# A change to a kernel

A Trainium2 kernel in raw Bass. Each change is traced through the code before it is run; then its result is given, and at the end why.

## The inputs

From the reference program:

~~~python
D_MODEL = 1024
BATCH = 1
SEQ = 512
DEPTH = 2
GDN_HEADS = 4
GDN_DK = 128
GDN_DV = 128
GDN_CONV = 4
GDN_CHUNK = 64
RWKV_HEADS = 8
RWKV_N = 64
RWKV_DECAY_LORA = 64
RWKV_AAA_LORA = 64
RWKV_GATE_LORA = 128
RWKV_LN_EPS = 64e-5
NSA_HEADS = 16
NSA_GROUPS = 2
NSA_HD = 64
CMP_LEN = 32
CMP_STRIDE = 16
CMP_HIDDEN = 256
SEL_BLOCK = 64
SEL_TOPN = 16
WINDOW = 512
NSA_QBLOCK = 64
ROPE_THETA = 500000.0
ROPE_DIM = NSA_HD // 4
D_FF = 4 * D_MODEL
NORM_EPS = 1e-6
GDN_QK_W = GDN_HEADS * GDN_DK
GDN_V_W = GDN_HEADS * GDN_DV
GDN_CONV_W = 2 * GDN_QK_W + GDN_V_W
GDN_W = GDN_CONV_W + GDN_V_W + 2 * GDN_HEADS
RWKV_W = RWKV_HEADS * RWKV_N
RWKV_IN_W = 3 * RWKV_W + RWKV_DECAY_LORA + RWKV_AAA_LORA + RWKV_GATE_LORA
AB_IN_W = GDN_W + RWKV_IN_W
AB_OUT_W = GDN_V_W + RWKV_W
NSA_KV_W = NSA_GROUPS * NSA_HD
NSA_IN_W = NSA_HEADS * NSA_HD + 6 * NSA_KV_W + 3 * NSA_HEADS
NSA_OUT_W = NSA_HEADS * NSA_HD
N_EVEN = (DEPTH + 1) // 2
N_ODD = DEPTH // 2
~~~

The reference program's inputs, by name, type and shape:

~~~text
x: float32 [1, 512, 1024]
positions: int32 [1, 512]
norm_mix_pre: float32 [2, 1024]
norm_mix_post: float32 [2, 1024]
norm_ffn_pre: float32 [2, 1024]
norm_ffn_post: float32 [2, 1024]
w_ffn_up: float32 [2, 1024, 4096]
w_ffn_down: float32 [2, 4096, 1024]
ab_w_in: float32 [1, 1024, 3848]
ab_w_out: float32 [1, 1024, 1024]
gdn_conv: float32 [1, 4, 1536]
gdn_a_log: float32 [1, 4]
gdn_dt_bias: float32 [1, 4]
gdn_norm: float32 [1, 128]
rwkv_mu: float32 [1, 1792]
rwkv_w0: float32 [1, 512]
rwkv_w2: float32 [1, 64, 512]
rwkv_a0: float32 [1, 512]
rwkv_a2: float32 [1, 64, 512]
rwkv_g2: float32 [1, 128, 512]
rwkv_k_k: float32 [1, 512]
rwkv_k_a: float32 [1, 512]
rwkv_r_k: float32 [1, 8, 64]
rwkv_ln_w: float32 [1, 512]
rwkv_ln_b: float32 [1, 512]
nsa_w_in: float32 [1, 1024, 1840]
nsa_w_out: float32 [1, 1024, 1024]
nsa_pe_k: float32 [1, 32, 64]
nsa_w1_k: float32 [1, 2048, 256]
nsa_w2_k: float32 [1, 256, 64]
nsa_pe_v: float32 [1, 32, 64]
nsa_w1_v: float32 [1, 2048, 256]
nsa_w2_v: float32 [1, 256, 64]
~~~

## The kernel

This version passes the check below. Parts that the changes do not touch are left out, as marked.

~~~python
from contextlib import ExitStack
import numpy as np
import concourse.bass as bass
from concourse import mybir
F32 = mybir.dt.float32
F32R = mybir.dt.float32r
I32 = mybir.dt.int32
ALU = mybir.AluOpType
ACT = mybir.ActivationFunctionType
AX = mybir.AxisListType
P = 128
T = 512
NT = T // P
D = 1024
KD = D // P
FF = 4096
NF = FF // P
RING = 4
GH, RH = 4, 8
RP = RH // 2
PAD = 4
# ... lines 22 to 29 left out
N_IN0 = 31
C_OUT0 = 32
# ... lines 32 to 46 left out
C_OFF, C_N = columns(CONST_PARTS)
# ... lines 48 to 55 left out
        lo, hi = C_OFF[name]
# ... lines 57 to 82 left out
        self.e, self.sem, self.base, self.n = eng, sem, 0, 0
    def link(self, ins):
        ins.then_inc(self.sem, 1)
        self.n += 1
        self.e.wait_ge(self.sem, self.base + self.n)
    def sig(self, ins, sem, value):
        ins.then_inc(sem, 1)
        self.e.wait_ge(sem, value)
# ... lines 91 to 98 left out
def program(nc, wstream, x, pos, params, consts, rows, out):
    with ExitStack() as ctx:
        sems = {}
        def sem(name):
            if name not in sems:
                sems[name] = ctx.enter_context(nc.semaphore(name))
            return sems[name]
        def sb(name, shape, dt=F32, c=ctx):
            return c.enter_context(nc.sbuf_tensor(name, shape, dt))
        bank = [ctx.enter_context(nc.psum_tensor(f"bank{i}", [P, 512], F32)) for i in range(8)]
        ring = sb("ring", [P, RING, D])
        con = sb("con", [P, C_N])
        par = sb("par", [P, P_N])
        xres = sb("xres", [P, NT, D])
        early = ExitStack()
        nrh = sb("nrh", [8, T], F32R, c=early)
        nrl = sb("nrl", [8, T], F32R, c=early)
        early.close()
        rowbuf = sb("rowbuf", [P, D])
        spare = sb("spare", [P, 1])
        spare_act = sb("spare_act", [P, 1])
# ... lines 120 to 122 left out
        def PR(name):
            return par[:, P_OFF[name][0]:P_OFF[name][1]]
        ident, ones, incl, bones = C("ident"), C("ones"), C("incl"), C("bones")
        eps = C("eps")[:, 0:1]
        ln_eps = C("eps")[:, 1:2]
        x_d = x.rearrange("(i p) d -> p i d", p=P)
        out_d = out.rearrange("(i p) d -> p i d", p=P)
        def dense(c, tag):
            return [sb(f"{n}{tag}", [P, k, w], F32R, c=c) for n, k, w in
# ... lines 132 to 147 stand in the diff
        l0p = ExitStack()
        D0 = dense(l0p, "0")
        baT = sb("baT", [2 * GH, T], c=l0p)
# ... lines 151 to 184 stand in the diff
        mh = ExitStack()
        hh = sb("hh", [P, HF, T], F32R, c=mh)
        hl = sb("hl", [P, HF, T], F32R, c=mh)
        mh.close()
        wh_o, wl_o = (sb(n, [P, RING, D], F32R, c=ml) for n in ("wh_o", "wl_o"))
        sb("rest", [P, 2 * HF * T - 2 * RING * D], c=ml)
# ... lines 191 to 201 stand in the diff
            eng.wait_ge(sem("stage_done"), 4 * n)
# ... lines 203 to 210 left out
        def stream(sp):
# ... lines 212 to 217 left out
            sp.dma_start(par[:, 0:P_EARLY], params[:, 0:P_EARLY]).then_inc(sem("par_early"), 16)
            load(2)
            sp.dma_start(par[:, P_EARLY:], params[:, P_EARLY:]).then_inc(sem("par_loaded"), 16)
            sp.dma_start(con[:, C_EARLY:], consts[:, C_EARLY:]).then_inc(sem("con_loaded"), 16)
            load(3)
            first = C_OUT0 // RING - 1
            def refill(it, c, base):
                sp.wait_ge(sem("w_lo"), it * RING + (base + c + 1))
                sp.dma_start(slot(c), wstream[bass.ds(it * RING + (base + RING + c), 1)].rearrange("a p d -> (a p) d")).then_inc(slot_sems[c], 16)
# ... lines 227 to 233 stand in the diff
        def split_hi(a, dn, c, it=0, per=0, reused=True):
            a.e.wait_ge(slot_sems[c % RING], it * (16 * per // RING) + 16 * (c // RING + 1))
            if reused:
                a.e.wait_ge(sem("w_used"), it * per + c + 1)
            a.sig(a.e.activation(dn[2][:, c % RING, :], slot(c), ACT.Copy), sem("w_hi"), it * per + c + 1)
        def used(eng, c, it=0, per=0):
            eng.wait_ge(sem("w_used"), it * per + (c + 1 + RING))
        def split_lo(v, dn, c, it=0, per=0):
            v.e.wait_ge(sem("w_hi"), it * per + c + 1)
            v.sig(v.e.tensor_tensor(dn[3][:, c % RING, :], slot(c), dn[2][:, c % RING, :].bitcast(F32), ALU.subtract), sem("w_lo"), it * per + c + 1)
# ... lines 244 to 255 left out
                ins.then_inc(sem("turned"), 1)
        def turned(dn, i, h):
            v = (slice(None), slice(4 * h, 4 * h + 4), slice(i * P, (i + 1) * P))
            return dn[0][v], dn[1][v], bank[2 * i + h][:, :].rearrange("p (k t) -> p k t", k=4)
        def norm_act(a, dn, ut):
            def high(i):
                a.e.wait_ge(sem("turned"), i + 1)
                for h in range(2):
                    hi, _, src = turned(dn, i, h)
                    a.sig(a.e.activation(hi, src, ACT.Copy), sem("high_done"), 2 * i + h + 1)
            for i in range(NT):
                if i >= 2:
                    a.e.wait_ge(sem("turned"), i - 1)
# ... lines 269 to 274 left out
        def norm_dve(v, dn, ut, row):
            def low(i):
                for h in range(2):
                    hi, lo, src = turned(dn, i, h)
                    v.e.wait_ge(sem("high_done"), 2 * i + h + 1)
# ... lines 280 to 289 left out
        def pre_in(act, c, row):
            act.dma_start(row[:, :], rows[5 + c:6 + c, :].to_broadcast([P, D])).then_inc(sem("pre_loaded"), 16)
        def row_in(act, r):
            act.dma_start(rowbuf[:, :], rows[r:r + 1, :].to_broadcast([P, D])).then_inc(sem("row_loaded"), 16)
# ... lines 294 to 359 left out
        Z_BANK = (3, 0, 1, 2)
# ... lines 361 to 373 left out
                    ins.then_inc(sem("turned"), 1)
# ... lines 375 to 383 left out
                    e.wait_ge(sem("turned"), 2 * i + h + 1)
                    e.activation(hi, src, ACT.Copy).then_inc(sem("high_done"), 1)
# ... lines 386 to 408 left out
                    e.wait_ge(sem("high_done"), 2 * i + h + 1)
# ... lines 410 to 446 left out
            def squares(j):
                pe.wait_ge(sem("sq_done"), j + 1)
                window = C("rows2")[:, 15 - 2 * j:23 - 2 * j] if j < 4 else C("row")[:, 19 - j:27 - j]
                pe.matmul(bank[6 if j < 4 else 7][0:8, :], window, sq[:, j % 2, :], start=(j in (0, 4)), stop=(j in (3, 11))).then_inc(sem("ss_ready"), 1)
            def spread_norm(j):
                if j in (0, 4):
                    pe.wait_ge(sem("inv_norm"), 1 if j == 0 else 2)
                if j == 0:
                    pe.wait_ge(sem("by_pool"), 1)
# ... lines 456 to 458 left out
                    pe.wait_ge(sem("normed"), j - 1)
                elif j == 4:
                    pe.wait_ge(sem("normed"), 4)
                    pe.wait_ge(sem("bonus_sb"), 1)
                elif j >= 8:
                    pe.wait_ge(sem("normed"), j - 3)
# ... lines 465 to 467 left out
            def bonuses():
                pe.wait_ge(sem("rk_done"), 4)
                for i in range(NT):
                    for b in range(4):
                        ins = pe.matmul(bank[4][:, i * RH + 2 * b:i * RH + 2 * b + 2], rk[:, b, i * P:(i + 1) * P], bones[:, 0:P:64],
                                        start=True, stop=True)
                ins.then_inc(sem("bonus_ready"), 1)
# ... lines 475 to 518 left out
        def proj0_dve(v):
# ... lines 520 to 563 left out
                e.wait_ge(sem("sq_done"), b + 1)
# ... lines 565 to 569 left out
                e.wait_ge(sem("root"), n)
                e.reciprocal(nr[:, :], nr[:, :]).then_inc(sem("nr_done"), 1)
            def inverse_lo(n):
                e.wait_ge(sem("nr_hi"), n)
                e.tensor_tensor(nrl[:, :], nr[:, :], nrh[:, :].bitcast(F32), ALU.subtract).then_inc(sem("inv_norm"), 1)
# ... lines 575 to 578 left out
                    v.sig(e.tensor_tensor(kkT[:, j, :], kkT[:, j, :], n, ALU.mult), sem("normed"), j + 1)
                    e.scalar_tensor_tensor(aT[:, j, :], kkT[:, j, :], -1.0, aT[:, j, :], ALU.mult, ALU.mult)
                elif j < 8:
                    e.scalar_tensor_tensor(F(j - 4), F(j - 4), float(P) ** -0.5, n, ALU.mult, ALU.mult).then_inc(sem("normed"), 1)
                else:
                    e.tensor_tensor(F(j - 4), F(j - 4), n, ALU.mult).then_inc(sem("normed"), 1)
# ... lines 585 to 619 left out
            for c in range(NTB + 2, N_IN0):
                split_lo(v, D0, c)
                if c == NTB + 2:
# ... lines 623 to 631 stand in the diff
            e.tensor_copy(spread[:, 4:12, :], ident[:, 0:8].unsqueeze(2).to_broadcast([P, 8, P])).then_inc(sem("by_pool"), 1)
            for j, p in enumerate(MIXED):
# ... lines 634 to 636 left out
                    e.wait_ge(sem("shifted"), j - 1)
                e.tensor_tensor(tmpd[:, j % 2, :], fT[:, b, PAD - 1:PAD - 1 + T], F(b), ALU.subtract).then_inc(sem("diff"), 1)
        def proj0_act(a):
            e = a.e
            def square(j, src):
                if j >= 2:
                    e.wait_ge(sem("ss_ready"), j - 1)
                e.activation(sq[:, j % 2, :], src, ACT.Square).then_inc(sem("sq_done"), 1)
# ... lines 645 to 648 left out
            def a_gate():
                for b in range(4):
                    e.wait_ge(sem("a_ready"), b + 1)
                    e.activation(aT[:, b, :], bank[4 + b][:, :], ACT.Sigmoid, bias=PR("a0")[:, b:b + 1]).then_inc(sem("a_done"), 1)
# ... lines 653 to 668 left out
            def root(n):
                e.wait_ge(sem("ss_ready"), 4 if n == 1 else 12)
                if n == 2:
                    e.wait_ge(sem("inv_norm"), 1)
                e.activation(nr[:, :], bank[6 if n == 1 else 7][0:8, :], ACT.Sqrt, bias=eps[0:8]).then_inc(sem("root"), 1)
            def root_hi(n):
                e.wait_ge(sem("nr_done"), n)
                if n == 2:
                    e.wait_ge(sem("spread"), 4)
                e.activation(nrh[:, :], nr[:, :], ACT.Copy).then_inc(sem("nr_hi"), 1)
# ... lines 679 to 681 left out
            for p in range(NTB):
# ... lines 683 to 710 left out
                if SLOT[p] is None:
                    e.activation(baT[:, :], bank[p % 4][0:8, :], ACT.Copy).then_inc(sem("fT_in"), 1)
                else:
# ... lines 714 to 722 stand in the diff
            return slice(n * P, (n + 1) * P)
        def b4(i):
            return bank[i][:, :].rearrange("p (h c) -> p h c", h=4)
# ... lines 726 to 741 left out
        def event(n, lv, gr):
# ... lines 743 to 750 stand in the diff
                    e.wait_ge(sem("gbc_ready"), n)
                e.tensor_copy(gB[:, :, :], gs[:, n, 0, :].unsqueeze(2).to_broadcast([P, GH, P])).then_inc(sem("gB_in"), 1)
# ... lines 753 to 756 left out
            def level_a(n, lv):
                for part, (lo, hi) in enumerate(((0, 2), (2, 3), (3, 6))):
                    if lv == 1 and part == 0:
                        e.wait_ge(sem("qk_masked"), 2 * n + 2)
                    elif lv == 1:
                        e.wait_ge(sem("sc_sb"), RH * n + (2 if part == 1 else RH))
                    if lv > 2 or n:
                        e.wait_ge(sem("x_ready"), event(n, lv - 2, part // 2))
                    src = Ds[:, n % 2] if part == 0 else SC[n % 2][:, 2 * lo - 4:2 * hi - 4, 0:P]
                    dst = Ac[:, lv % 2, lo:hi, :].rearrange("p a c -> p (a c)")
                    e.tensor_copy(as_half(dst, lv), half_of(src, lv, 1)).then_inc(sem("ac_in"), 1)
            gates(0)
            decays(0)
            for k in range(NT):
# ... lines 771 to 782 stand in the diff
                    ins = pe.transpose(bank[dst][:, q * P:(q + 1) * P], src(q), ident)
                ins.then_inc(sem("pre_turned"), 1)
            def gates(n):
                pe.wait_ge(sem("gB_in"), n + 1)
                if n:
                    pe.wait_ge(sem("vrt_sb"), n)
# ... lines 789 to 817 left out
            def scores(n, p):
# ... lines 819 to 821 left out
                if p < 2:
# ... lines 823 to 828 stand in the diff
                        lhs = aT[r, p, tok(n)] if a == 0 else fT[r, KRB + p, tcol(n)]
# ... lines 830 to 833 left out
            def turn_nb(n):
                pe.wait_ge(sem("sc_sb"), RH * n + 7)
# ... lines 836 to 866 left out
                        pe.wait_ge(sem("o_done" if g else "s_done"), n)
# ... lines 868 to 879 left out
            def turn_t(n):
                for g in range(3):
                    pe.wait_ge(sem("t_sb"), even(n, LEVELS - 1, min(g, 1)))
# ... lines 883 to 888 stand in the diff
                pe.wait_ge(sem("vrt_sb"), min(m + 2, NT))
# ... lines 890 to 918 left out
                if not last:
                    for h in range(GH):
                        ins = pe.matmul(bank[3][:, h * P:(h + 1) * P], lws[:, m, h * P:(h + 1) * P], VN[:, h, :], start=True, stop=True)
# ... lines 922 to 927 stand in the diff
                pe.wait_ge(sem("ub_sb"), m + 1)
                if m:
                    for p in range(RP):
# ... lines 931 to 936 left out
                ins.then_inc(sem("yr_ready"), 1)
                if not last:
                    for h in range(RH):
                        p, r = h // 2, slice(64 * (h % 2), 64 * (h % 2) + 64)
                        dst = bank[6][r, 64 * p:64 * p + 64]
# ... lines 942 to 947 stand in the diff
# ... lines 948 to 955 left out
            for k in range(NT):
# ... lines 957 to 961 left out
                if ahead:
# ... lines 963 to 968 stand in the diff
# ... lines 969 to 975 left out
# ... lines 976 to 981 stand in the diff
# ... lines 982 to 992 left out
# ... lines 993 to 1000 stand in the diff
                    e.wait_ge(sem("cum_ready"), 2 * n + c + 1)
                    e.activation(exq[:, 2 * c:2 * c + 2, :], two, ACT.Exp)
                    e.activation(exn[:, 2 * c:2 * c + 2, :], two[:, :, P:2 * P], ACT.Exp, scale=-1.0)
# ... lines 1004 to 1024 left out
                e.activation(fT[:, VRB:VRB + 4, tcol(n)], b4(6), ACT.Copy).then_inc(sem("vrt_sb"), 1)
            def level_u(n, lv):
                for g in range(2):
                    e.wait_ge(sem("t_sb"), even(n, lv - 1, g))
                    src = half_of(trio(Ti, g).rearrange("p a b c -> p (a b) c"), lv, 1)
                    e.activation(as_half(trio(Tc, g).rearrange("p a c -> p (a c)"), lv), src, ACT.Copy).then_inc(sem("tc_sb"), 1)
                for g in range(2):
                    e.wait_ge(sem("u_turned"), event(n, lv, g))
                    e.activation(trio(U, g), b4(3 + g)[:, 0:3, :], ACT.Copy).then_inc(sem("u_sb"), 1)
# ... lines 1034 to 1058 left out
            for k in range(NT):
# ... lines 1060 to 1066 left out
                level_u(k, 2)
# ... lines 1068 to 1083 stand in the diff
            same = C("same").rearrange("p (l c) -> p l c", l=LEVELS - 1)
# ... lines 1085 to 1113 left out
            def level_x(n, lv):
                for g in range(2):
                    e.wait_ge(sem("x_ready"), event(n, lv, g))
                    m = same[:, lv - 1, :].unsqueeze(1).to_broadcast([P, 3, 64])
                    e.tensor_tensor(trio(Xb, g), bank[g][:, 0:192].rearrange("p (a c) -> p a c", a=3), m, ALU.mult).then_inc(sem("x_sb"), 1)
            def level_t(n, lv):
                for g in range(2):
                    e.wait_ge(sem("y_ready"), event(n, lv, g))
                    for q in range(2):
# ... lines 1123 to 1128 stand in the diff
                    vt = fT[:, VB + h, tcol(m)]
                    ins = e.scalar_tensor_tensor(vt, b4(3)[:, h, :], gcol(m, 2, h), vt, ALU.mult, ALU.add)
                ins.then_inc(sem("vv_done"), 1)
            def recur(m):
                last = m == NT - 1
# ... lines 1134 to 1143 left out
                if m:
                    e.wait_ge(sem("o1_sb"), m)
                    e.tensor_tensor(o, b4(4), o, ALU.subtract).then_inc(sem("o_done"), 1)
# ... lines 1147 to 1153 stand in the diff
                    e.wait_ge(sem("p_ready"), m + 1)
# ... lines 1155 to 1171 left out
            for k in range(NT):
# ... lines 1173 to 1184 left out
                if ahead:
# ... lines 1186 to 1191 stand in the diff
                level_t(k, 3)
                if ahead:
                    scores(k + 1, 0)
                level_x(k, 4)
# ... lines 1196 to 1310 stand in the diff
            ins.then_inc(sem("tile_done"), 1)
            for k in range(KD):
# ... lines 1313 to 1320 left out
        def o_ready(eng, first, n, i, h):
            if i < NT - 1 or h == 0:
                eng.wait_ge(sem("tile_done"), 7 * (n // 2) + i + 1)
            else:
# ... lines 1325 to 1336 stand in the diff
                    post_half(a, i, h, bank[2 * i + h][:, :], "o_sq", 4 * n + 2 * i + h + 1)
# ... lines 1338 to 1352 left out
            ahead_hi(a, first + KD + 3, first + 3)
# ... lines 1354 to 1361 stand in the diff
            e.wait_ge(sem("pre_loaded"), 16 * (n + 2))
            def scaled(i, h):
                return ffo[:, i, half(h)]
            def scale(i):
# ... lines 1366 to 1656 left out
            a.e.dma_start(posi[:, :], pos).then_inc(sem("aux_loaded"), 16)
# ... lines 1658 to 1663 left out
            e.wait_ge(sem("aux_loaded"), 48)
# ... lines 1665 to 1683 left out
        def prep_pool(g):
            for kv in range(2):
                for gr in range(KG):
                    src = f1[:, :, KC + kv * KVW + gr * HD:KC + kv * KVW + (gr + 1) * HD].unsqueeze(2).to_broadcast([P, NT, 2, HD])
                    g.sig(g.e.tensor_copy(dup[:, kv, gr], src), sem("dup_done"), 2 * kv + gr + 1)
            g.sig(g.e.memset(X2[:, :, :, T - 1:], 0.0), sem("zeroed"), 1)
# ... lines 1690 to 1925 left out
        def att_pool(g):
            e = g.e
            e.memset(yat[:, :, :], 0.0)
            e.memset(vx[:, :, :, :, HD:], 1.0)
            for b, v0 in enumerate((VS, VW)):
                ins = e.tensor_copy(vx[:, :, b, :, 0:HD], f1[:, :, v0:v0 + KVW].rearrange("p k (g d) -> p k g d", d=HD))
            ins.then_inc(sem("v_in"), 1)
# ... lines 1933 to 1988 left out
        def att_act(a):
            e = a.e
            def exps(g, i):
                w = (i + 1) * P
                e.wait_ge(sem("s_max"), NT * g + max(i, 1) + 1)
                e.activation(pb[:, i, 0:w], s_of(i), ACT.Exp, bias=nmax[:, g % 2, i:i + 1]).then_inc(sem("p_sb"), 1)
            for i in range(NT):
                exps(0, i)
            for g in range(NG):
                cmp_act(a, g)
                turned_out(e, g, 1)
                turned_out(e, g, 2)
                for i in range(NT):
                    if i == 2:
                        turned_out(e, g, 3)
                    if g + 1 < NG:
                        exps(g + 1, i)
# ... lines 2006 to 2036 left out
        def yturn_pe(pe):
            for i in range(NT):
                for k in range(KD):
                    ins = pe.transpose(bank[2 * i + k // 4][:, (k % 4) * P:(k % 4 + 1) * P], yat[:, i, k * P:(k + 1) * P], ident)
                ins.then_inc(sem("turned"), 1)
        def yturn_act(a):
            for i in range(NT):
                a.e.wait_ge(sem("turned"), 12 + i + 1)
                for h in range(2):
                    hi, _, src = turned(DM, i, h)
                    a.sig(a.e.activation(hi, src, ACT.Copy), sem("high_done"), 16 + 2 * i + h + 1)
        def yturn_dve(v):
            for i in range(NT):
                for h in range(2):
                    v.e.wait_ge(sem("high_done"), 16 + 2 * i + h + 1)
                    hi, lo, src = turned(DM, i, h)
                    v.link(v.e.tensor_tensor(lo, src, hi.bitcast(F32), ALU.subtract))
        block = ctx.enter_context(nc.Block())
        @block.sync
        def _(sp):
            stream(sp)
        @block.gpsimd
        def _(pool):
# ... lines 2060 to 2062 left out
            meet(pool, 1)
            proj0_pool(g)
# ... lines 2065 to 2078 stand in the diff
            pe.wait_ge(sem("con_early"), 16)
            norm_pe0(pe)
# ... lines 2081 to 2100 stand in the diff
        def _(act):
# ... lines 2102 to 2105 left out
            meet(act, 1)
# ... lines 2107 to 2127 stand in the diff
            for i in range(NT):
                act.wait_ge(sem("x_new"), 24 + 2 * i + 2)
                act.dma_start(out_d[:, i, :], xres[:, i, :]).then_inc(sem("x_moved"), 16)
            act.wait_ge(sem("x_moved"), 16 * NT)
        @block.vector
        def _(dve):
            v = Chain(dve, sem("dve_chain"))
            norm_dve0(v)
            meet(dve, 1)
# ... lines 2137 to 2155 stand in the diff
    k, n = w.shape[0] // P, w.shape[1] // cols
# ... lines 2157 to 2199 left out
    rows = _np.stack([w["norm_mix_post"][0], w["norm_ffn_post"][0], w["norm_mix_post"][1], w["norm_ffn_post"][1],
                      _np.concatenate([w["rwkv_ln_w"][0], w["rwkv_ln_b"][0]]),
                      w["norm_mix_pre"][0], w["norm_ffn_pre"][0], w["norm_mix_pre"][1], w["norm_ffn_pre"][1]])
# ... lines 2203 to 2215 left out
~~~

## The check

Each version is built for the chip and then run in the instruction-level simulator with its race detector on. The run must end, and the outputs must be finite and agree with the reference within bounds. A version can fail by a data race, a semaphore race, a deadlock, NaN or inf, wrong values, a read of memory that it has not written, or a refusal by the build. The simulator fills memory that was never written with NaN and refuses most reads of bytes that still belong to an earlier tile.

## Change 1, to the kernel above

~~~diff
--- before.py
+++ after.py
@@ -132,16 +132,17 @@
                     (("uh", KD, T), ("ul", KD, T), ("wh", RING, D), ("wl", RING, D))]
         l0 = ExitStack()
         fT = sb("fT", [P, 26, PAD + T], c=l0)
+        gst = sb("gst", [P, 4, 16], c=l0)
+        gs = sb("gs", [P, NT, 7, GH], c=l0)
+        bonus = sb("bonus", [P, NT, RH], c=l0)
+        hst = sb("hst", [P, 5, NT, RH], c=l0)
         early = ExitStack()
         spread = sb("spread", [P, 12, P], F32R, c=early)
         nr = sb("nr", [8, T], c=early)
         early.close()
         z = sb("z", [P, NT, 512], c=l0)
         lws = sb("lws", [P, NT, 512], c=l0)
-        gst = sb("gst", [P, 4, 16], c=l0)
-        gs = sb("gs", [P, NT, 7, GH], c=l0)
         QB, KB, VB, RB, KRB, VRB, WA, GD = 0, 4, 8, 12, 16, 20, 24, 25
-        bonus = sb("bonus", [P, NT, RH], c=l0)
         kkT = sb("kkT", [P, 4, T], c=l0)
         aT = sb("aT", [P, 4, T], c=l0)
         sq0 = kkT[:, :, :].rearrange("p (a b) t -> p a (b t)", a=2)
@@ -151,34 +152,27 @@
         tmpc = sb("tmpc", [P, 2, T], c=l0p)
         l0p.close()
         l0t = ExitStack()
+        Ti = sb("Ti", [P, 6, 2, P], c=l0t)
         exq = sb("exq", [P, RP, 2 * P], c=l0t)
-        exn = sb("exn", [P, RP, P], c=l0t)
         est = sb("est", [P, NT, 2, RP], c=l0t)
         e12 = sb("e12", [P, RP], c=l0t)
         RA = sb("RA", [P, 2, RP, 2, P], c=l0t)
-        Xb = sb("Xb", [P, 6, 64], c=l0t)
-        U = sb("U", [P, 6, P], c=l0t)
-        Ti = sb("Ti", [P, 6, 2, P], c=l0t)
         TT = sb("TT", [P, 12, P], c=l0t)
-        gB = sb("gB", [P, GH, P], c=l0t)
         Dn = sb("Dn", [P, 2, GH, P], c=l0t)
-        Ds = sb("Ds", [P, 2, GH, P], c=l0t)
         S = sb("S", [P, GH, P], c=l0t)
         Sr = sb("Sr", [P, RP, P], c=l0t)
         VN = sb("VN", [P, GH, P], c=l0t)
         Wb = sb("Wb", [P, 512], c=l0t)
         Ub = sb("Ub", [P, 512], c=l0t)
+        exn = sb("exn", [P, RP, P], c=l0t)
+        Xb = sb("Xb", [P, 6, 64], c=l0t)
+        U = sb("U", [P, 6, P], c=l0t)
+        gB = sb("gB", [P, GH, P], c=l0t)
+        Ds = sb("Ds", [P, 2, GH, P], c=l0t)
         Ac = sb("Ac", [P, 2, 6, P], c=l0t)
         Tc = sb("Tc", [P, 6, P], c=l0t)
-        SC = [x[:, :, :].rearrange("p a (b c) -> p (a b) c", b=2) for x in (xres, ring)]
+        SC = [x[:, :, :].rearrange("p a (b c) -> p (a b) c", b=2) for x in (ring, xres)]
         l0t.close()
-        l0m = ExitStack()
-        o_n = sb("o_n", [P, NT, 512], c=l0m)
-        y_n = sb("y_n", [P, NT, 512], c=l0m)
-        t1 = sb("t1", [P, NT, 512], c=l0m)
-        t2 = kkT
-        hst = sb("hst", [P, 8, NT, RH], c=l0m)
-        l0m.close()
         l0.close()
         ml = ExitStack()
         HF = NF // 2
@@ -191,11 +185,12 @@
         wh_m, wl_m = (sb(n, [P, RING, D], F32R, c=ml) for n in ("wh_m", "wl_m"))
         ffo = sb("ffo", [P, NT, D], c=ml)
         prerow = sb("prerow", [P, D], c=ml)
+        hraw = sb("hraw", [P, 2, T], c=ml)
+        sb("apart", [P, 1120], c=ml)
         uh_m, ul_m = (sb(n, [P, KD, T], F32R, c=ml) for n in ("uh_m", "ul_m"))
         DM = [uh_m, ul_m, wh_m, wl_m]
         DO = [uh_m, ul_m, wh_o, wl_o]
         DD = [uh_m, ul_m] + [x[:, :, :].rearrange("p (a b) t -> p a (b t)", a=RING) for x in (uh_m, ul_m)]
-        hraw = sb("hraw", [P, 2, T], c=ml)
         ml.close()
         def meet(eng, n):
             eng.drain().then_inc(sem("stage_done"), 1)
@@ -227,7 +222,7 @@
             for c in range(RING, C_OUT0):
                 sp.wait_ge(sem("w_lo"), c - RING + 1)
                 sp.dma_start(slot(c), wstream[stored(c)]).then_inc(slot_sems[c % RING], 16)
-            sp.wait_ge(sem("yr_ready"), NT)
+            sp.wait_ge(sem("yr_ready"), NT - 1)
             with sp.Fori(0, N_CHUNK // RING - 1 - first) as it:
                 for c in range(RING):
                     refill(it, c, first * RING)
@@ -623,9 +618,6 @@
                     shift(NTB - 1)
                 for j in range(4):
                     normed(4 + 4 * (c - NTB - 2) + j)
-            used(v.e, N_IN0)
-            for i in range(0, NT, 2):
-                e.tensor_copy(z[:, i, :], bank[Z_BANK[i]][:, :])
         def proj0_pool(g):
             e = g.e
             e.tensor_copy(spread[:, 0:4, :].rearrange("p b (h c) -> p (b h) c", h=2), ident[:, 0:8].unsqueeze(2).to_broadcast([P, 8, 64]))
@@ -714,9 +706,10 @@
                     e.activation(F(SLOT[p]), bank[p % 4][:, :], ACT.Copy).then_inc(sem("fT_in"), 1)
             for c in range(NTB + 2, N_IN0):
                 split_hi(a, D0, c)
+            e.activation(spare_act[:, :], eps, ACT.Silu)
             used(e, N_IN0)
-            for i in range(1, NT, 2):
-                e.activation(z[:, i, :], bank[Z_BANK[i]][:, :], ACT.Copy)
+            for i in range(NT):
+                e.activation(z[:, i, :], bank[Z_BANK[i]][:, :], ACT.Silu)
         def tcol(n):
             return slice(PAD + n * P, PAD + (n + 1) * P)
         def tok(n):
@@ -743,8 +736,39 @@
             return X_PER * n + 2 * (lv - 1) + gr + 1
         def trio(x, gr):
             return x[:, 3 * gr:3 * gr + 3]
+        def heads8(x):
+            return x.rearrange("p b (c d) -> p b c d", c=2)
+        def o_of(m):
+            return fT[:, QB:QB + 4, tcol(m)]
+        def y_of(m):
+            return fT[:, RB:RB + 4, tcol(m)]
+        def b_of(m):
+            return fT[:, KRB:KRB + 4, tcol(m)]
+        def o_squares(m):
+            return fT[:, KB:KB + 4, tcol(m)]
+        def y_squares(m):
+            return fT[:, VB:VB + 4, tcol(m)]
+        def per_head(k, m):
+            return hst[:, k, m, :].rearrange("p (b c) -> p b c", c=2).unsqueeze(3).to_broadcast([P, 4, 2, 64])
         def chunk_pool(g):
             e = g.e
+            def bonuses(m):
+                if m < NT - 1:
+                    e.wait_ge(sem("p_ready"), m + 1)
+                else:
+                    e.wait_ge(sem("vrt_sb"), NT)
+                if m == 0:
+                    e.wait_ge(sem("aux_loaded"), 16)
+                w = bonus[:, m, :].rearrange("p (b c) -> p b c", c=2).unsqueeze(3).to_broadcast([P, 4, 2, 64])
+                g.link(e.tensor_tensor(heads8(b_of(m)), heads8(fT[:, VRB:VRB + 4, tcol(m)]), w, ALU.mult))
+                g.sig(e.tensor_tensor(b_of(m), b_of(m), rowbuf[:, 512:1024].rearrange("p (b c) -> p b c", b=4), ALU.add), sem("by_pool"), 1 + m + 1)
+            def gated(m):
+                e.wait_ge(sem("o_done"), m + 1)
+                e.wait_ge(sem("sq_done"), 12 + 2 * m + 1)
+                g.link(e.tensor_tensor(o_of(m), o_of(m), z[:, m, :].rearrange("p (b c) -> p b c", b=4), ALU.mult))
+            def scaled_o(m):
+                e.wait_ge(sem("inv_norm"), 3 + m // 3)
+                g.sig(e.tensor_tensor(o_of(m), o_of(m), hst[:, 1, m, 0:GH].unsqueeze(2).to_broadcast([P, GH, P]), ALU.mult), sem("by_pool"), 5 + m + 1)
             e.memset(Sr[:, :, :], 0.0).then_inc(sem("state_init"), 1)
             def gates(n):
                 if n:
@@ -771,12 +795,24 @@
                 ahead = k + 1 < NT
                 if ahead:
                     gates(k + 1)
-                for lv in (1, 2, 3):
-                    level_a(k, lv)
+                level_a(k, 1)
+                level_a(k, 2)
+                if k:
+                    bonuses(k - 1)
+                level_a(k, 3)
                 if ahead:
                     decays(k + 1)
-                for lv in (4, 5, 6):
-                    level_a(k, lv)
+                else:
+                    bonuses(k)
+                level_a(k, 4)
+                level_a(k, 5)
+                level_a(k, 6)
+                if k:
+                    gated(k - 1)
+            for m in range(NT - 1):
+                scaled_o(m)
+            gated(NT - 1)
+            scaled_o(NT - 1)
         def chunk_pe(pe):
             def turn(dst, src):
                 for q in range(4):
@@ -823,6 +859,8 @@
                     pe.wait_ge(sem("qk_masked"), 2 * n + p + 1)
                 if p >= 2:
                     pe.wait_ge(sem("sc_sb"), RH * n + 2 * (p - 1))
+                if p == 1 and n >= 2:
+                    pe.wait_ge(sem("normed"), 12 + n - 1)
                 for a, src in enumerate((aT, fT)):
                     for h in (2 * p, 2 * p + 1):
                         r = slice(64 * (h % 2), 64 * (h % 2) + 64)
@@ -883,6 +921,19 @@
                     for q in range(4):
                         ins = pe.transpose(bank[g][:, q * P:(q + 1) * P], Ti[:, 2 * g + q // 2, q % 2, :], ident)
                     ins.then_inc(sem("tt_turned"), 1)
+            def gate_product(m):
+                if m == NT - 1:
+                    pe.wait_ge(sem("normed"), 12 + m)
+                pe.matmul(bank[2][:, :], fT[:, GD, tcol(m)], PR("g2"), start=True, stop=True).then_inc(sem("g_ready"), 1)
+            def turn_o(m):
+                pe.wait_ge(sem("m_sb"), m + 1)
+                pe.wait_ge(sem("by_pool"), 5 + m + 1)
+                if m == 2:
+                    pe.wait_ge(sem("o_low"), 1)
+                for x, b in ((o_of(m), OB[m]), (y_of(m), OB[m] + 1)):
+                    for q in range(4):
+                        ins = pe.transpose(bank[b][:, q * P:(q + 1) * P], x[:, q, :], ident)
+                ins.then_inc(sem("turned"), 1)
             def recur(m):
                 last = m == NT - 1
                 hv = lambda x, p, h: x[:, VRB + p, PAD + m * P + 64 * (h % 2):PAD + m * P + 64 * (h % 2) + 64]
@@ -922,6 +973,8 @@
                     ins.then_inc(sem("s_ready"), 1)
                 if m:
                     pe.wait_ge(sem("o1_sb"), m)
+                if last:
+                    turn_o(0)
                 for h in range(GH):
                     ins = pe.matmul(bank[4][:, h * P:(h + 1) * P], Dn[:, m % 2, h, :], VN[:, h, :], start=True, stop=True)
                 ins.then_inc(sem("o2_ready"), 1)
@@ -942,6 +995,9 @@
                         pe.matmul(dst, aT[:, p, m * P + r.start:m * P + r.stop], Ub[:, 64 * h:64 * h + 64], start=True, stop=False)
                         ins = pe.matmul(dst, fT[:, KRB + p, PAD + m * P + r.start:PAD + m * P + r.stop], hv(fT, p, h), start=False, stop=True)
                     ins.then_inc(sem("p_ready"), 1)
+                if last:
+                    turn_o(1)
+                    turn_o(2)
             pe.wait_ge(sem("state_init"), 1)
             gates(0)
             cumulate(0)
@@ -963,6 +1019,8 @@
                     gates(k + 1)
                     cumulate(k + 1)
                 level_y(k, 1)
+                if k:
+                    gate_product(k - 1)
                 if ahead:
                     turn_v(k + 1)
                     turn_k(k + 1)
@@ -976,6 +1034,8 @@
                 level_y(k, 3)
                 if ahead:
                     scores(k + 1, 1)
+                else:
+                    gate_product(k)
                 level_x(k, 4)
                 if ahead:
                     scores(k + 1, 2)
@@ -993,8 +1053,34 @@
                 level_y(k, 6)
                 turn_t(k)
             recur(NT - 1)
+            return turn_o
+        OB = (0, 2, 0, 6)
+        def high_o(a, m):
+            a.e.wait_ge(sem("turned"), 8 + m + 1)
+            for h in range(2):
+                hi, _, src = turned_o(m, h)
+                a.sig(a.e.activation(hi, src, ACT.Copy, scale=PR("gnorm") if h == 0 else 1.0), sem("high_done"), 8 + 2 * m + h + 1)
+        def low_o(v, m):
+            for h in range(2):
+                v.e.wait_ge(sem("high_done"), 8 + 2 * m + h + 1)
+                hi, lo, src = turned_o(m, h)
+                ins = v.e.scalar_tensor_tensor(lo, src, PR("gnorm") if h == 0 else 1.0, hi.bitcast(F32), ALU.mult, ALU.subtract)
+                v.link(ins) if h == 0 else v.sig(ins, sem("o_low"), m + 1)
+        def turned_o(m, h):
+            w = (slice(None), slice(4 * h, 4 * h + 4), tok(m))
+            return DM[0][w], DM[1][w], b4(OB[m] + h)
         def chunk_act(a):
             e = a.e
+            e.dma_start(rowbuf[:, :], rows[4:5, :].to_broadcast([P, D])).then_inc(sem("aux_loaded"), 16)
+            def squares(m):
+                e.wait_ge(sem("o_done"), m + 1)
+                a.sig(e.activation(o_squares(m), o_of(m), ACT.Square), sem("sq_done"), 12 + 2 * m + 1)
+                e.wait_ge(sem("y_done"), m + 1)
+                a.sig(e.activation(y_squares(m), y_of(m), ACT.Square), sem("sq_done"), 12 + 2 * m + 2)
+            def roots(n, tiles):
+                e.wait_ge(sem("ss_sb"), n)
+                a.link(e.activation(hst[:, 0, tiles, 0:GH], hst[:, 0, tiles, 0:GH], ACT.Sqrt, bias=eps, scale=1.0 / P))
+                a.sig(e.activation(hst[:, 3, tiles, :], hst[:, 3, tiles, :], ACT.Sqrt, bias=ln_eps, scale=1.0 / 64), sem("root"), 2 + n)
             def exps(n):
                 for c in range(2):
                     two = bank[5 + c][:, :].rearrange("p (b t) -> p b t", b=2)
@@ -1068,16 +1154,39 @@
                 if ahead:
                     values(k + 1)
                     keys(k + 1)
-                for lv in (3, 4, 5):
-                    level_u(k, lv)
+                level_u(k, 3)
+                if k:
+                    squares(k - 1)
+                level_u(k, 4)
+                level_u(k, 5)
                 if ahead:
                     turned_nb(k + 1)
                     turned_kt(k + 1)
                 level_u(k, 6)
                 if ahead:
                     turned_vr(k + 1)
+                else:
+                    roots(1, slice(0, 3))
                 turned_t(k)
             recur(NT - 1)
+            def split_o(k):
+                split_hi(a, [None, None] + list(o_weights(C_OUT0 + k, C_OUT0)), C_OUT0 + k, reused=False)
+            split_o(0)
+            high_o(a, 0)
+            split_o(1)
+            high_o(a, 1)
+            squares(NT - 1)
+            e.dma_start(xres[:, :, :], x_d).then_inc(sem("aux_loaded"), 16)
+            pre_in(e, 1, prerow)
+            high_o(a, 2)
+            roots(2, slice(3, 4))
+            split_o(2)
+            split_o(3)
+            e.wait_ge(sem("normed"), 12 + NT)
+            row_in(e, 0)
+            high_o(a, 3)
+            for k in range(4, KD):
+                split_o(k)
         def chunk_dve(v):
             e = v.e
             tri = con[:, C_OFF["strict"][0]:C_OFF["incl"][1]].unsqueeze(1).to_broadcast([P, 2, 2 * P])
@@ -1123,6 +1232,27 @@
                         t = half_of(trio(Ti, g)[:, :, q, :], lv, 0)
                         ins = e.tensor_tensor(t, as_half3(bank[3 * q + g][:, 0:192], lv), t, ALU.add)
                     ins.then_inc(sem("t_sb"), 1)
+            A = fT[:, WA, PAD:].rearrange("p (b c) -> p b c", b=4)
+            def gate_parts(m):
+                e.wait_ge(sem("g_ready"), m + 1)
+                e.wait_ge(sem("by_pool"), 1 + m + 1)
+                v.link(e.tensor_tensor(A, b4(2), rowbuf[:, 0:512].rearrange("p (b c) -> p b c", b=4), ALU.mult))
+                v.sig(e.tensor_tensor(b_of(m), b4(2), b_of(m), ALU.mult), sem("normed"), 12 + m + 1)
+            def square_sums(m):
+                e.wait_ge(sem("sq_done"), 12 + 2 * m + 1)
+                v.link(e.tensor_reduce(hst[:, 0, m, 0:GH], o_squares(m), AX.X, ALU.add))
+                e.wait_ge(sem("sq_done"), 12 + 2 * m + 2)
+                ins = e.tensor_reduce(hst[:, 3, m, :].rearrange("p (b c) -> p b c", c=2), heads8(y_squares(m)), AX.X, ALU.add)
+                v.sig(ins, sem("ss_sb"), m - 1) if m >= 2 else v.link(ins)
+            def weighted(m):
+                v.link(e.tensor_tensor(y_of(m), y_of(m), A, ALU.mult))
+            def inverses(n, tiles):
+                e.wait_ge(sem("root"), 2 + n)
+                v.link(e.reciprocal(hst[:, 1, tiles, 0:GH], hst[:, 0, tiles, 0:GH]))
+                v.sig(e.reciprocal(hst[:, 4, tiles, :], hst[:, 3, tiles, :]), sem("inv_norm"), 2 + n)
+            def finished(m):
+                v.link(e.tensor_tensor(heads8(y_of(m)), heads8(y_of(m)), per_head(4, m), ALU.mult))
+                v.sig(e.tensor_tensor(y_of(m), y_of(m), b_of(m), ALU.add), sem("m_sb"), m + 1)
             def corrected(m):
                 e.wait_ge(sem("ks_ready"), m)
                 for h in range(GH):
@@ -1147,7 +1277,9 @@
                 else:
                     e.tensor_copy(o, b4(4)).then_inc(sem("o_done"), 1)
                 e.wait_ge(sem("yr_ready"), m + 1)
-                e.tensor_copy(fT[:, RB:RB + 4, tcol(m)], b4(5)).then_inc(sem("y_done"), 1)
+                y = heads8(b4(5))
+                v.link(e.tensor_reduce(hst[:, 2, m, :].rearrange("p (b c) -> p b c", c=2), y, AX.X, ALU.add))
+                e.scalar_tensor_tensor(heads8(y_of(m)), per_head(2, m), -1.0 / 64, y, ALU.mult, ALU.add).then_inc(sem("y_done"), 1)
                 if not last:
                     e.wait_ge(sem("cum_read"), 2 * m + 4)
                     v.link(e.tensor_tensor(e12[:, :], est[:, m, 1, :], est[:, m + 1, 0, :], ALU.mult))
@@ -1186,6 +1318,8 @@
                     scaled(k + 1)
                 level_x(k, 2)
                 level_t(k, 2)
+                if k:
+                    gate_parts(k - 1)
                 level_x(k, 3)
                 if ahead:
                     products(k + 1)
@@ -1196,115 +1330,63 @@
                 if ahead:
                     scores(k + 1, 1)
                 level_t(k, 4)
+                if k:
+                    square_sums(k - 1)
                 if ahead:
                     scores(k + 1, 2)
                 level_x(k, 5)
+                if k:
+                    weighted(k - 1)
                 if ahead:
                     scores(k + 1, 3)
+                else:
+                    gate_parts(k)
                 level_t(k, 5)
                 level_x(k, 6)
                 level_t(k, 6)
+            inverses(1, slice(0, 3))
             corrected(NT - 1)
+            for m in range(NT - 1):
+                finished(m)
             recur(NT - 1)
-        def tile4(x, i):
-            return x[:, i, :].rearrange("p (b c) -> p b c", b=4)
-        def o_of(i):
-            return fT[:, QB:QB + 4, PAD + i * P:PAD + (i + 1) * P]
-        def v_of(i):
-            return fT[:, VRB:VRB + 4, PAD + i * P:PAD + (i + 1) * P]
-        def out0_pool(g):
-            e = g.e
-            e.wait_ge(sem("aux_loaded"), 16)
-            for i in range(NT):
-                vt = v_of(i)
-                w = bonus[:, i, :].rearrange("p (b c) -> p b c", c=2).unsqueeze(3).to_broadcast([P, 4, 2, 64])
-                vh = vt.rearrange("p b (c d) -> p b c d", c=2)
-                g.link(e.tensor_tensor(vh, vh, w, ALU.mult))
-                g.sig(e.tensor_tensor(vt, vt, rowbuf[:, 512:1024].rearrange("p (b c) -> p b c", b=4), ALU.add), sem("by_pool"), 1 + i + 1)
-            e.wait_ge(sem("inv_norm"), 3)
-            e.wait_ge(sem("z_silu"), 1)
-            for i in range(NT):
-                g.link(e.tensor_tensor(tile4(o_n, i), o_of(i), hst[:, 1, i, 0:GH].unsqueeze(2).to_broadcast([P, GH, P]), ALU.mult))
-                g.sig(e.tensor_tensor(o_n[:, i, :], o_n[:, i, :], z[:, i, :], ALU.mult), sem("by_pool"), 5 + i + 1)
-        def out0_act(a):
-            e = a.e
-            e.dma_start(rowbuf[:, :], rows[4:5, :].to_broadcast([P, D])).then_inc(sem("aux_loaded"), 16)
-            for i in range(NT):
-                e.activation(tile4(t2, i), o_of(i), ACT.Square).then_inc(sem("sq_done"), 1)
-            a.link(e.activation(z[:, :, :], z[:, :, :], ACT.Silu))
-            e.sem_inc(sem("z_silu"), 1)
-            for i in range(NT):
-                e.wait_ge(sem("normed"), 12 + i + 1)
-                e.activation(t1[:, i, :], y_n[:, i, :], ACT.Square).then_inc(sem("sq_done"), 1)
-            e.wait_ge(sem("ss_sb"), 1)
-            a.link(e.activation(hst[:, 0, :, 0:GH], hst[:, 0, :, 0:GH], ACT.Sqrt, bias=eps, scale=1.0 / P))
-            a.sig(e.activation(hst[:, 3, :, :], hst[:, 3, :, :], ACT.Sqrt, bias=ln_eps, scale=1.0 / 64), sem("root"), 3)
-            for i in range(NT):
-                e.wait_ge(sem("turned"), 8 + i + 1)
-                for h in range(2):
-                    hi, _, src = turned(DM, i, h)
-                    a.sig(e.activation(hi, src, ACT.Copy, scale=PR("gnorm") if h == 0 else 1.0), sem("high_done"), 8 + 2 * i + h + 1)
-        def out0_dve(v):
-            e = v.e
-            hd = lambda x: x.rearrange("p b (c d) -> p b c d", c=2)
-            h8 = lambda k, i: hst[:, k, i, :].rearrange("p (b c) -> p b c", c=2)
-            w3 = lambda x: x.unsqueeze(3).to_broadcast([P, 4, 2, 64])
-            for i in range(NT):
-                y = fT[:, RB:RB + 4, PAD + i * P:PAD + (i + 1) * P]
-                v.link(e.tensor_reduce(h8(2, i), hd(y), AX.X, ALU.add))
-                v.link(e.tensor_scalar(h8(2, i), h8(2, i), 1.0 / 64, None, ALU.mult))
-                v.sig(e.tensor_tensor(hd(tile4(y_n, i)), hd(y), w3(h8(2, i)), ALU.subtract), sem("normed"), 12 + i + 1)
-                e.wait_ge(sem("sq_done"), 12 + i + 1)
-                v.link(e.tensor_reduce(hst[:, 0, i, 0:GH], tile4(t2, i), AX.X, ALU.add))
-            for i in range(NT):
-                e.wait_ge(sem("sq_done"), 16 + i + 1)
-                ins = e.tensor_reduce(h8(3, i), hd(tile4(t1, i)), AX.X, ALU.add)
-                v.link(ins) if i < NT - 1 else v.sig(ins, sem("ss_sb"), 1)
-            e.wait_ge(sem("root"), 3)
-            v.sig(e.reciprocal(hst[:, 1, :, 0:GH], hst[:, 0, :, 0:GH]), sem("inv_norm"), 3)
-            v.link(e.reciprocal(hst[:, 4, :, :], hst[:, 3, :, :]))
-            e.wait_ge(sem("aux_loaded"), 16)
-            e.wait_ge(sem("g_ready"), 1)
-            for i in range(NT):
-                yn = tile4(y_n, i)
-                v.link(e.tensor_tensor(hd(yn), hd(yn), w3(h8(4, i)), ALU.mult))
-                v.link(e.tensor_tensor(y_n[:, i, :], y_n[:, i, :], rowbuf[:, 0:512], ALU.mult))
-                e.wait_ge(sem("by_pool"), 1 + i + 1)
-                v.link(e.tensor_tensor(yn, yn, v_of(i), ALU.add))
-                v.sig(e.tensor_tensor(y_n[:, i, :], bank[4 + i][:, :], y_n[:, i, :], ALU.mult), sem("m_sb"), i + 1)
-            for i in range(NT):
-                for h in range(2):
-                    e.wait_ge(sem("high_done"), 8 + 2 * i + h + 1)
-                    hi, lo, src = turned(DM, i, h)
-                    v.link(e.scalar_tensor_tensor(lo, src, PR("gnorm") if h == 0 else 1.0, hi.bitcast(F32), ALU.mult, ALU.subtract))
-        def out0_pe(pe):
-            for i in range(NT):
-                ins = pe.matmul(bank[4 + i][:, :], fT[:, GD, PAD + i * P:PAD + (i + 1) * P], PR("g2"), start=True, stop=True)
-            ins.then_inc(sem("g_ready"), 1)
-            for i in range(NT):
-                pe.wait_ge(sem("m_sb"), i + 1)
-                pe.wait_ge(sem("by_pool"), 5 + i + 1)
-                for q in range(4):
-                    pe.transpose(bank[2 * i][:, q * P:(q + 1) * P], o_n[:, i, q * P:(q + 1) * P], ident)
-                for q in range(4):
-                    ins = pe.transpose(bank[2 * i + 1][:, q * P:(q + 1) * P], y_n[:, i, q * P:(q + 1) * P], ident)
-                ins.then_inc(sem("turned"), 1)
+            def split_o(k):
+                split_lo(v, [None, None] + list(o_weights(C_OUT0 + k, C_OUT0)), C_OUT0 + k)
+            split_o(0)
+            low_o(v, 0)
+            low_o(v, 1)
+            split_o(1)
+            square_sums(NT - 1)
+            weighted(NT - 1)
+            low_o(v, 2)
+            inverses(2, slice(3, 4))
+            finished(NT - 1)
+            split_o(2)
+            split_o(3)
+            low_o(v, 3)
+            for k in range(4, KD):
+                split_o(k)
         def o_weights(c, first):
             return DM[2:] if c - first < RING else DO[2:]
-        def oproj_pe(pe, first, n):
+        def oproj_pe(pe, first, n, turn_o=None):
             mh, ml_ = DM[:2]
+            if n == 0:
+                pe.wait_ge(sem("o_low"), 3)
             def product(i, h, k):
                 c = first + k
                 wh, wl = o_weights(c, first)
                 t = slice(i * P, (i + 1) * P)
                 return mm3(pe, bank[2 * i + h][:, :], mh[:, k, t], ml_[:, k, t], wh[:, c % RING, half(h)], wl[:, c % RING, half(h)], k == 0, k == KD - 1)
             for k in range(KD):
+                if n == 0 and k == 4:
+                    turn_o(3)
                 weights(pe, first + k)
                 for i in range(2):
                     for h in range(2):
                         ins = product(i, h, k)
                     if k == KD - 1:
                         ins.then_inc(sem("tile_done"), 1)
+            if n == 0:
+                pe.wait_ge(sem("o_low"), 4)
             for h in range(2):
                 for k in range(KD):
                     ins = product(2, h, k)
@@ -1325,12 +1407,11 @@
                 used(eng, first + KD - 1)
         def oproj_act(a, n, first):
             e = a.e
-            if n == 0:
-                e.dma_start(xres[:, :, :], x_d).then_inc(sem("aux_loaded"), 16)
-            row_in(e, n)
-            pre_in(e, n + 1, prerow)
-            for k in range(KD):
-                split_hi(a, [None, None] + list(o_weights(first + k, first)), first + k, reused=False)
+            if n:
+                row_in(e, n)
+                pre_in(e, n + 1, prerow)
+                for k in range(KD):
+                    split_hi(a, [None, None] + list(o_weights(first + k, first)), first + k, reused=False)
             def post(i):
                 for h in range(2):
                     o_ready(e, first, n, i, h)
@@ -1354,8 +1435,9 @@
             high_out(a, DM, n, 3)
         def oproj_dve(v, n, first):
             e = v.e
-            for k in range(KD):
-                split_lo(v, [None, None] + list(o_weights(first + k, first)), first + k)
+            if n:
+                for k in range(KD):
+                    split_lo(v, [None, None] + list(o_weights(first + k, first)), first + k)
             if n == 0:
                 e.wait_ge(sem("aux_loaded"), 32)
             e.wait_ge(sem("row_loaded"), 16 * (n + 1))
@@ -2065,14 +2147,11 @@
             meet(pool, 2)
             chunk_pool(g)
             meet(pool, 3)
-            out0_pool(g)
+            prep_pool(g)
             meet(pool, 4)
+            att_pool(g)
             meet(pool, 5)
-            prep_pool(g)
             meet(pool, 6)
-            att_pool(g)
-            meet(pool, 7)
-            meet(pool, 8)
         @block.tensor
         def _(pe):
             pe.sem_inc(sem("w_used"), RING)
@@ -2081,20 +2160,17 @@
             meet(pe, 1)
             proj0_pe(pe)
             meet(pe, 2)
-            chunk_pe(pe)
-            meet(pe, 3)
-            out0_pe(pe)
-            meet(pe, 4)
-            oproj_pe(pe, C_OUT0, 0)
+            turn_o = chunk_pe(pe)
+            oproj_pe(pe, C_OUT0, 0, turn_o)
             mlp_pe(pe, C_MLP0, 0)
             proj1_pe(pe)
+            meet(pe, 3)
+            prep_pe(pe)
+            meet(pe, 4)
+            att_pe(pe)
             meet(pe, 5)
-            prep_pe(pe)
+            yturn_pe(pe)
             meet(pe, 6)
-            att_pe(pe)
-            meet(pe, 7)
-            yturn_pe(pe)
-            meet(pe, 8)
             oproj_pe(pe, C_OUT1, 2)
             mlp_pe(pe, C_MLP1, 1)
         @block.scalar
@@ -2107,21 +2183,18 @@
             proj0_act(a)
             meet(act, 2)
             chunk_act(a)
-            meet(act, 3)
-            out0_act(a)
-            meet(act, 4)
             oproj_act(a, 0, C_OUT0)
             row_in(act, 1)
             pre_in(act, 2, prerow)
             mlp_act(a, C_MLP0, 0)
             proj1_act(a)
+            meet(act, 3)
+            prep_act(a)
+            meet(act, 4)
+            att_act(a)
             meet(act, 5)
-            prep_act(a)
+            yturn_act(a)
             meet(act, 6)
-            att_act(a)
-            meet(act, 7)
-            yturn_act(a)
-            meet(act, 8)
             oproj_act(a, 2, C_OUT1)
             row_in(act, 3)
             mlp_act(a, C_MLP1, 1)
@@ -2137,19 +2210,16 @@
             proj0_dve(v)
             meet(dve, 2)
             chunk_dve(v)
-            meet(dve, 3)
-            out0_dve(v)
-            meet(dve, 4)
             oproj_dve(v, 0, C_OUT0)
             mlp_dve(v, C_MLP0, 0)
             proj1_dve(v)
+            meet(dve, 3)
+            prep_dve(v)
+            meet(dve, 4)
+            att_dve(v)
             meet(dve, 5)
-            prep_dve(v)
+            yturn_dve(v)
             meet(dve, 6)
-            att_dve(v)
-            meet(dve, 7)
-            yturn_dve(v)
-            meet(dve, 8)
             oproj_dve(v, 2, C_OUT1)
             mlp_dve(v, C_MLP1, 1)
 def chunks_of(w, cols, kper):
~~~

### Trace

1. The hunks, in order.
- Layout: `gst`, `gs`, `bonus`, `hst` move before `z`. `Ti` moves to the front of `l0t`; `exn`, `Xb`, `U`, `gB`, `Ds` to its end, before `Ac`, `Tc`. `SC` becomes (ring, xres). `l0m` goes; `apart` is added and `hraw` moves.
- `stream`: waits `yr_ready` 3, not 4.
- `proj0`: the scalar engine writes all of `z` with Silu.
- Chunk stage: the old `out0_*` work is spread over pool, PE, scalar and vector, using bank 2, `OB` banks 0-3, 6, 7, and semaphores `by_pool`, `sq_done`, `ss_sb`, `root`, `inv_norm`, `normed`, `m_sb`, `o_low`, `turned`.
- `oproj_*`: for n=0 the splits move into the chunk functions, and `turn_o(3)` runs at k=4.
- Meets are renumbered 1 to 6.

2. Layout in bytes, per partition. `fT` is 0..53664; `gst` to 53920, `gs` to 54368, `bonus` to 54496, `hst` to 55136. `z` ends at 63328, `lws` 71520, `kkT` 79712, `aT` 87904, `Ti` 94048, `exq` 98144, `est` 98272, `e12` 98288, `RA` 106496, `TT` 112640, `Dn` 116736, `S` 118784, `Sr` 120832, `VN` 122880, `Wb` 124928, `Ub` 126976. `exn` to `Tc` follow, to 148992. In `ml`: `wh_m` 65536..81920, `wl_m` ..98304, `ffo` ..114688, `prerow` ..118784, `hraw` ..122880, `apart` ..127360, `uh_m` ..143744, `ul_m` ..160128. `con` and `par` sizes are left out, so no total can be formed.

3. Does `high_o(0)` write `uh_m` over live data? It starts at 127360, past `Ub`. It covers `exn`, `Xb`, `U`, `gB`, `Ds`, `Ac` and, with `ul_m`, `Tc`. The write waits `turned` 9, from a PE transpose issued inside `recur(3)`, after `turn_t(3)`. PE reads of `Xb` to `Tc` came earlier in matmul order, and pool, scalar and vector writes into them were consumed by those reads; `exn` is read by vector in `scaled`, before `rk_ready`, which PE's `scores` awaits.

4. `split_o(0)`, scalar, writes `wh_m` slot 0, 65536..69632, over `lws`. The printed `lws` read is under `if not last`, so m=2 is its last. The slot load needs `yr_ready` 3, which follows that read. Slot 1 reaches `kkT`, used to prepare scores. The vector writes `wl_m` slot 0, 81920..86016, in `aT`. The last printed `aT` read is before `p_ready` 3, awaited in vector `recur(2)`. Slot 1 touches `Ti`, last read by `turn_t(3)`. Other `lws` reads, on left-out lines, are unseen.

5. Ring against `SC`. Chunk 2 uses ring, chunk 3 uses xres. Within `recur(2)`, after `yr_ready` 3 the PE issues only the `aT`, `Ub` and `fT` products, and the scores of chunk 3 that it reads later are in xres, so refilling ring is safe. The x load into xres follows `squares(3)`, which waits `y_done` 4; that follows `yr_ready` 4, the last `SC[1]` read. Is the chunk-31 load into slot 3 settled before the scores of chunk 0 write ring? Its waiter is not printed; formerly ring was first written for chunk 1. This stays open without visible evidence of a fault.

6. `prerow`, 114688..118784, covers the upper half of `Dn` and all of `S`. `pre_in` follows `squares(3)`, hence `o_done` 4 and `y_done` 4. Those close the `Dn`, `S` and `Sr` reads.

7. Rowbuf. Pool waits `aux_loaded` 16 at m=0; vector gets it through `by_pool` 2. The second `aux_loaded` DMA lies behind `ss_sb`, which follows that pool wait, so increments cannot mix. `row_in(e, 0)` waits `normed` 16, after the last vector read and, through `by_pool` 5, the last pool read.

8. Counts. `sq_done` starts at 12 and goes 13, 14, ..., 19, 20. `by_pool` is 1, then 2..5 from bonuses, 6..9 from `scaled_o`. `ss_sb` is 1 at m=2, 2 at m=3. `root` and `inv_norm` reach 3 and 4; `3 + m // 3` gives 3, 3, 3, 4. `normed` reaches 16, `turned` 12 and `high_done` 16 as before. Any hidden later absolute use of `root` or `inv_norm` is unseen.

9. Bank 2. `gate_product(k-1)` writes after `level_y(k, 1)`. At k=1, `scores(2, 1)` waits `normed` 13, which is `gate_parts(0)`. At k=2, `scores(3, 1)` waits 14. At k=3, `gate_product(3)` waits 15; `turn_t(3)` waits a `t_sb` from the last level, issued after `gate_parts(3)` on vector. Destinations of `turn_v` and `turn_k` are left out.

10. Banks of `turn_o`. Tile 0 takes banks 0, 1 before o2. Is scalar's `turned_t(3)` read of bank 1 over? PE has waited `o1_sb` 3, signalled in the scalar recurrence placed after `turned_t`, and the Trainium skill's TensorE page says ScalarE is strict FIFO. Tile 2 reuses 0, 1 after `o_low` 1, signalled after both halves are lowered. `oproj_pe` waits `o_low` 3 before banks 0-3; tile 3 uses 6, 7 and its product waits `o_low` 4. That handoff is complete.

11. Deadlock. PE `turn_o(0)` needs `m_sb` 1 and `by_pool` 6. Vector runs `inverses(1)`, `corrected(3)`, `finished(0..2)` before its `recur(3)`; `root` 3 comes from `roots(1)` before scalar `recur(3)`. Pool `gated(2)` needs `sq_done` 17, from chunk 3. At the end vector `low_o(2)` needs `turn_o(2)`, which needs only `o_low` 1. `turn_o(3)` at k=4 needs chunks 32..35, split before either `high_o(3)` or `low_o(3)`. `bonuses(k-1)` needs `p_ready` k before `level_a(k, 3)`; PE's `recur(k-1)` placement is hidden, so this closes only if it precedes level 3.

12. In-place overwrites. `bonuses(m)` overwrites KRB after `p_ready` for m<3; m=3 has no such read, and `level_a(3, 3)` has already waited on chunk-3 `x_ready`. `o_squares` fills KB and `y_squares` fills VB after `o_done` and `y_done`. `gated` waits the square. `A` is read by `weighted(2)` before `gate_parts(3)` rewrites it. `wh_o` and `wl_o` cover `fT` blocks 0..15, first written after `turned` 12, when o, y and the squares are dead.

13. Values. y becomes (y-mean)·g·w·inv + g·(bonus·v + b), equal to the old g·(yn·w + bonus·v + b). o·silu(z)·inv equals the old product. The centring instruction takes only one PSUM tensor, the other input being SBUF `hst`, as the PSUM page demands; pool operands are all SBUF.

14. Meets: pool reaches meet 3 early with its single increment; each of four engines counts once per stage, so 4n holds. In `z`, `spread` and `nr` lie below; `used(e, N_IN0)` orders the PE reads first.

15. No printed line yields a fault. The riskiest new access is `high_o` writing `uh_m` while the recurrence is live; it is closed by `wait_ge(sem("turned"), 8 + m + 1)` with the `apart` padding. Residual doubt lies in the hidden bank choices, the chunk-31 load and the space total. The forecast is a pass.

Verdict before the run: it passes the check (chance of passing: 75 in 100).

### Result

The version passed the check. It also gave the right result on a Trainium2 chip.

## Why change 1 passed

A near version failed with a data race:

~~~text
RaceCondition: Single-core race (core 0)
WRITE(nrh) without proper synchronization with prior op WRITE(rowbuf) that updates aux_loaded to 16, but this WRITE only waited on aux_loaded >= 0. The prior op is SDMA packets on HWDGE queue of Activation (qActDynamicHW) engines 0,1,2,3,4,5,6,7,8,9,10,11,12,13,14,15 (#2 on engine 0).
Prior Instruction I-10001 : ACT DMACopy wait:S[stage_done]>=4 out=[dt.float32@rowbuf_set:[[1024, 128], [1, 1024]]] in=[dt.float32@in_rows_dram_set+4096:[[0, 128], [1, 1024]]] queue=qActDynamicHW mode=Copy oob_is_err=True cce_op=AluOpType.bypass single_packet=False ant_dge_precooked=True  update:S[aux_loaded]+=16
[cut]
~~~

From that version to this one:

~~~diff
--- before.py
+++ after.py
@@ -631,5 +631,4 @@
         def proj0_act(a):
             e = a.e
-            e.dma_start(rowbuf[:, :], rows[4:5, :].to_broadcast([P, D])).then_inc(sem("aux_loaded"), 16)
             def square(j, src):
                 if j >= 2:
@@ -1073,4 +1072,5 @@
         def chunk_act(a):
             e = a.e
+            e.dma_start(rowbuf[:, :], rows[4:5, :].to_broadcast([P, D])).then_inc(sem("aux_loaded"), 16)
             def squares(m):
                 e.wait_ge(sem("o_done"), m + 1)
~~~

The easiest break is the `rowbuf` load, since those bytes had an earlier owner. `nrh` and `nrl` are allocated in `early`, which is closed before `rowbuf` is allocated. The two [8, T] buffers take 2048 bytes per partition each, which matches `rowbuf`'s 4096. This overlap comes from the code, and the message confirms it for `nrh`.

During `proj0_act`, `root_hi` writes `nrh`. The near version issued the row-4 DMA at the top of `proj0_act`. Its instruction waits only `stage_done>=4`, and the write of `nrh` "only waited on aux_loaded >= 0", so nothing ordered the DMA against it.

Here the same DMA is the first instruction of `chunk_act`, behind `meet(act, 2)`. `eng.drain()` and `eng.wait_ge(sem("stage_done"), 4 * n)` with n = 2 put the projection's uses of `nrh` and `nrl` before it. Issue order on the scalar queue would not have done this in the near version: the DMA's data lands when its semaphore says so.

The readers are held by `if m == 0: e.wait_ge(sem("aux_loaded"), 16)` on pool and by `by_pool` on vector. The later reload waits for `normed` 16.

The trace in hindsight. The forecast was right, but no step reached the risk that the near version shows. Step 7 ordered the row load against its readers and the later reload, yet never asked what held `rowbuf`'s bytes before; `nrh` and `nrl` are missing from step 2's layout too.

Step 11 is false in "needs only `o_low` 1": `turn_o(2)` also waits `m_sb` 3 and `by_pool` 8. Both are produced before it is needed, so the conclusion stands.

Steps 4, 5, 8, 9 and 11 left points on left-out lines: other `lws` reads, the chunk-31 load, later semaphore uses, the `turn_v`/`turn_k` banks and the place of PE's `recur`. The pass of the check reports no fault there, nor in the space total. The chip run adds a right result.

To carry over. When a DMA prefetch is added or moved across a stage boundary, list which earlier-scoped buffers share its destination bytes and check that a drain or completion wait covers their last accesses before the DMA is issued, as well as checking its readers.
